# A change to a kernel

A Trainium2 kernel in raw Bass. Each change is traced through the code before it is run; then its result is given, and at the end why.

## The inputs

From the reference program:

~~~python
D_MODEL = 1024
BATCH = 1
SEQ = 512
DEPTH = 2
GRID_W = 64
CTX_LEN = 256
EPS = 1e-6
ROPE_THETA = 10000.0
Q_BLOCK = 128
A_HEADS = 8
A_NOPE = 64
A_ROPE = 32
A_V = 64
A_QK = A_NOPE + A_ROPE
KV_LORA = 256
Q_LORA = 768
A_WIDTH = A_HEADS * A_V
B_HEADS = 4
B_DK = 64
B_DV = 128
B_KW = B_HEADS * B_DK
B_WIDTH = B_HEADS * B_DV
GATE_RANK = 16
GATE_TAU = 16.0
CHUNK = 64
C_HEADS = 16
C_HD = 64
C_WIDTH = C_HEADS * C_HD
WIN_ROWS = 8
WIN_COLS = 16
EVEN_SPLITS = (Q_LORA, KV_LORA, A_ROPE, A_WIDTH, B_KW, B_KW, B_WIDTH, 2 * GATE_RANK, B_WIDTH)
EVEN_IN = sum(EVEN_SPLITS)
ODD_IN = 4 * C_WIDTH
N_EVEN = (DEPTH + 1) // 2
N_ODD = DEPTH // 2
HEAD_DIM = 64
N_HEADS_MOBA = 8
N_HEADS_DIL = 8
N_HEADS_EVEN = N_HEADS_MOBA + N_HEADS_DIL
EVEN_WIDTH = N_HEADS_EVEN * HEAD_DIM
MOBA_BLOCK = 256
MOBA_TOPK = 3
MOBA_Q_CHUNK = 32
DIL_PAIRS = ((128, 1), (512, 4), (2048, 16))
N_HEADS_DIFF = 8
DIFF_HEAD_DIM = 64
DIFF_WIDTH = N_HEADS_DIFF * 2 * DIFF_HEAD_DIM
DIFF_Q_BLOCK = 128
def setup_inputs(seed=0):
    out = dict(first_inputs(seed))
    for name, value in second_inputs(seed + 1).items():
        if name != "x":
            out[name + "_2"] = value
    return out
def setup_inputs(seed=0):
    import zlib
    import numpy as np
    out = dict(_drawn_inputs(seed))
    spreads = {}
    factors = {'norm_g': 2.777,
     'ev_q_norm': 8.0,
     'ev_w_uq': 3.455,
     'ev_kv_norm': 8.0,
     'ev_q_gain': 8.0,
     'ev_k_gain': 8.0,
     'ev_gate_b': 6.049,
     'ev_gla_norm': 5.365,
     'od_q_gain': 8.0,
     'od_k_gain': 8.0,
     'od_rpb': 8.0,
     'even_norm_2': 7.739,
     'odd_lambda_q1_2': 7.984,
     'odd_lambda_k1_2': 5.828,
     'odd_lambda_k2_2': 5.196,
     'odd_subln_2': 3.956,
     'ffn_conv_b_2': 8.0,
     'ffn_norm_2': 3.674}
    for name, (base, spread) in spreads.items():
        noise = np.random.default_rng([zlib.crc32(name.encode()), seed]).standard_normal(out[name].shape)
        drawn = base * np.exp(spread * noise) if base else spread * noise
        out[name] = jnp.asarray(drawn.astype(out[name].dtype))
    for name, factor in factors.items():
        out[name] = (out[name] * factor).astype(out[name].dtype)
    return out
~~~

## The kernel

This version passes the check below. Parts that the changes do not touch are left out, as marked.

~~~python
import math
from contextlib import ExitStack
import numpy as np
import concourse.bass as bass
from concourse import mybir
F32 = mybir.dt.float32
F32R = mybir.dt.float32r
ACT = mybir.ActivationFunctionType
ALU = mybir.AluOpType
AX = mybir.AxisListType
D, L, C = 1024, 512, 256
N = L + C
# ... lines 13 to 15 left out
FC = D_FF // 128
# ... lines 17 to 20 left out
GLR, GK, GQ, GV, QLAT, KVLAT, ZA, ZB, ROW = 0, 1, 3, 5, 9, 15, 17, 21, 25
EV_CHUNKS = 25
# ... lines 23 to 27 left out
FIRST_TILE = {}
# ... lines 29 to 35 left out
ADA_TILE = [TILES, TILES + 4, 0, 4]
# ... lines 37 to 52 left out
def program(nc, tokens, cond, weights, vec, con, gate_w, rpb, late, lam_in, out):
    ctx = ExitStack()
    with ctx:
# ... lines 56 to 62 left out
        SB = sbuf("SB", 53184 - 2 * KC * N - SLOTS * TILE)
        PS = ctx.enter_context(nc.psum_tensor("PS", [128, 8, 512], F32))
        sems = {}
        def sem(name):
            if name not in sems:
                sems[name] = ctx.enter_context(nc.semaphore(name))
            return sems[name]
# ... lines 70 to 73 left out
        def chunked(t, at, chunks, width, parts=128):
            return t[0:parts, at:at + chunks * width].rearrange("p (c n) -> p c n", c=chunks)
        def view(at, chunks, width, parts=128):
            return chunked(SB, at, chunks, width, parts)
        def hview(at, chunks, width, parts=128):
# ... lines 79 to 85 left out
        MOD = SB[:, area(96):top[0]].rearrange("p (c s) -> p c s", s=2)
# ... lines 87 to 93 left out
        BIG = (top[0] + 7) // 8 * 8
# ... lines 95 to 101 left out
        IDENT = con_("ident", 128)
# ... lines 103 to 129 left out
        PROJ = view(BIG, EV_CHUNKS + 1, N)
        TMP = BIG + (EV_CHUNKS + 1) * N
# ... lines 132 to 134 left out
        GLOG = [hview(1536 * z, 6, 256) for z in range(2)]
# ... lines 136 to 139 left out
        KTS = [view(TMP + 4608, 2, N), hview(1536, 2, N)]
# ... lines 141 to 143 left out
        def tiles(name, n, body):
# ... lines 145 to 149 left out
            def turn(eng):
                def one(i):
                    for j in range(SLOTS):
                        body(i + (head + j) // 8, (head + j) % 8, i + (g0 + head) // SLOTS, j)
                if full >= 2:
                    with eng.Fori(0, full) as i:
                        one(i)
                elif full == 1:
                    one(0)
                for t in range(head + SLOTS * full, n):
                    body(t // 8, t % 8, (g0 + t) // SLOTS, (g0 + t) % SLOTS)
# ... lines 161 to 178 left out
        def after(name):
            i = NAMES.index(name) + 1
            return evacuated(NAMES[i]) if i < len(NAMES) else tuple(ev_now)
        def wait_projected(eng, name):
            a, d = after(name)
            if a:
                eng.wait_ge(sem("evac_act"), a)
            eng.wait_ge(sem("evac_dve"), d)
# ... lines 187 to 195 left out
        def project_pe(pe, name, n, src, k, ntok, m=128, ready=None):
            a0, d0, split = ev_base[name]
            if a0:
                pe.wait_ge(sem("evac_act"), a0)
            if d0:
                pe.wait_ge(sem("evac_dve"), d0)
            banks = 8 if ntok == L else 4
            def body(q, s, rnd, slot):
                pe.wait_ge(sem(f"w_ready{slot}"), (rnd + 1) * 16)
                if not (isinstance(q, int) and 8 * q + s < banks):
                    if split == "both":
                        cnt = q * 4 + ((s // 2 - 3) if banks == 8 else ((s - 4) // 2 + 1))
                        pe.wait_ge(sem("evac_dve" if s % 2 else "evac_act"), cnt + (d0 if s % 2 else a0))
                    else:
                        pe.wait_ge(sem("evac_dve"), q * 8 + (s + 1 - banks + d0))
                for c in range(k):
                    if ready and isinstance(q, int) and 8 * q + s == 0:
                        pe.wait_ge(sem(ready[0]), ready[1] + c + 1)
                    for b, lo, hi in halves(ntok):
                        bank = s if banks == 8 else 2 * (s % 4) + b
# ... lines 216 to 219 left out
        class Modulation:
            def __init__(self, k, bank, turned_bank, row):
                self.k, self.bank, self.turned_bank, self.row = k, bank, turned_bank, row
                self.t0 = ADA_TILE[k] if k < 4 else FIRST_TILE["ada1"] + 4 * (k - 4) if k < 10 else FIRST_TILE["ada2"] + 4 * (k - 10)
                self.chunk = 4 * ADA[k]
            def pe(self, pe):
                for j in range(4):
                    t = self.t0 + j
                    if self.k < 2:
                        w = RAW[:, 4 * self.k + j, :]
                        pe.wait_ge(sem(f"raw_in{4 * self.k + j}"), 16)
                    else:
                        w = W[:, t % SLOTS, :]
                        pe.wait_ge(sem(f"w_ready{t % SLOTS}"), (t // SLOTS + 1) * 16)
                    for c in (2 * j, 2 * j + 1):
                        at = 32 * (c % 4)
                        last = pe.matmul(PS[at:at + 32, self.bank, :], COND[:, 32 * c:32 * c + 32],
                                         w[:, (c % 2) * 512:(c % 2) * 512 + 512], start=(c < 4), stop=(c >= 4))
                    last.then_inc(sem("raw_used" if self.k < 2 else "tile_used"), 1)
            def copied(self, act):
                if self.k < 2:
                    act.wait_ge(sem("raw_used"), 4 * self.k + 4)
                else:
                    act.wait_ge(sem("tile_used"), self.t0 + 4)
                act.activation(self.row, PS[:, self.bank, :], ACT.Copy).then_inc(sem("ada_copied"), 1)
            def turned(self, pe):
                pe.wait_ge(sem("ada_copied"), self.k + 1)
                if self.k == 3 or 5 <= self.k < 11:
                    pe.wait_ge(sem("mod_added"), self.k)
                for b in range(4):
                    last = pe.matmul(PS[:, self.turned_bank, 2 * b:2 * b + 2], self.row[:, b * 128:b * 128 + 128],
                                     SB[:, vec_at + VEC["sel"]:vec_at + VEC["sel"] + 2], start=True, stop=True)
                last.then_inc(sem("ada_turned"), 1)
            def added(self, v):
                v.wait_ge(sem("ada_turned"), self.k + 1)
                at = vec_at + VEC["ada_b"] + self.chunk
                v.tensor_tensor(MOD[:, self.chunk:self.chunk + 4, :], PS[:, self.turned_bank, 0:8].rearrange("p (c s) -> p c s", s=2),
                                SB[:, at:at + 4].unsqueeze(2).broadcast_to([128, 4, 2]), ALU.add).then_inc(sem("mod_added"), 1)
# ... lines 258 to 277 left out
        def late_hi_one(act, name, c):
            act.wait_ge(sem("evac_dve"), evacuated(LATE_NORMS[name][1])[1] + c + 1)
# ... lines 280 to 283 left out
        def late_squares_act(act, name):
            k = 8 * list(LATE_NORMS).index(name)
            for c in range(KC):
                act.wait_ge(sem("evac_dve"), evacuated(LATE_NORMS[name][1])[1] + c + 1)
# ... lines 288 to 290 left out
        def late_sum_dve(v, name):
            k = 8 * list(LATE_NORMS).index(name)
            c0 = norm(LATE_NORMS[name][0], 0)[1]
            for c in range(1, KC):
# ... lines 295 to 297 left out
                v.tensor_tensor(XSUM, XSQ[0] if c == 1 else XSUM, XSQ[c % 2], ALU.add).then_inc(sem("sq_taken"), 2 if c == 1 else 1)
        def late_sum_pe(pe, name):
            pe.wait_ge(sem("sq_taken"), 8 * list(LATE_NORMS).index(name) + 8)
            pe.wait_ge(sem("evac_dve"), after(LATE_NORMS[name][1])[1])
# ... lines 302 to 309 left out
        def final_squares_act(act):
            c0 = norm("n_fin", 8)[1]
            for c in range(KC):
                act.wait_ge(sem("evac_dve"), evacuated("down1")[1] + c + 1)
# ... lines 314 to 316 left out
        def final_sum_dve(v, c):
# ... lines 318 to 320 left out
            v.tensor_tensor(XSUM, XSQ[0] if c == 1 else XSUM, XSQ[c % 2], ALU.add).then_inc(sem("sq_taken"), 2 if c == 1 else 1)
        def final_sum_pe(pe):
            pe.wait_ge(sem("evac_dve"), evacuated("down1")[1] + 1)
# ... lines 324 to 329 left out
        def residual_split_dve(v, name, add):
            h0 = split_at[name][0]
            for c in range(KC + 1):
                if c < KC:
                    add(c)
                if c >= 1:
                    v.wait_ge(sem("h_hi"), h0 + c)
                    v.scalar_tensor_tensor(H_LO[:, c - 1, :], X[:, c - 1, 0:L], gain_late(name, c - 1), H_HI[:, c - 1, :].bitcast(F32),
                                           ALU.mult, ALU.subtract).then_inc(sem("h_lo"), 1)
# ... lines 339 to 388 left out
        half_at = {"ev_in": 0, "ev_out": EV_CHUNKS, "od_q": EV_CHUNKS + 8,
                   "od_out": (EV_CHUNKS + 38, EV_CHUNKS + 40), "e2_out": (EV_CHUNKS + 46, EV_CHUNKS + 48),
                   "df_out": (EV_CHUNKS + 54, EV_CHUNKS + 56)}
# ... lines 392 to 399 left out
        def first_pe(pe, t, h):
            pe.wait_ge(sem("half_lo"), 2 * t + h + 1)
            for c in range(4 * h, 4 * h + 4):
                if t == 0:
                    pe.wait_ge(sem("h_lo"), c + 1)
                hi, lo = (W_FIRST[:, t, k, c * 128:c * 128 + 128] for k in range(2))
                for b, at, end in halves(N):
                    dst = PS[:, 2 * t + b, 0:end - at]
                    pe.matmul(dst, hi, HN_HI[:, c, at:end], start=(c == 0), stop=False)
# ... lines 409 to 415 stand in the diff
                if early and 8 * q + s < 3:
                    return
                act.wait_ge(sem(f"w_ready{slot}"), (rnd + 1) * 16)
                for h in range(2):
                    if isinstance(q, int) and w0 + 8 * q + s == 0:
                        pass
                    elif h == 0:
                        act.wait_ge(sem("half_used"), q * 8 + (w0 + s))
                    else:
                        act.wait_ge(sem("tile_used"), q * 8 + (g0 + s))
                    act.activation(W_HALF[:, h, 0, :], W[:, slot, h * 512:h * 512 + 512], ACT.Copy)\
                       .then_inc(sem("half_hi"), 1)
                if early and 8 * q + s == 3:
                    take(0, 0)
# ... lines 430 to 436 stand in the diff
                for h in range(2):
                    if name == "ev_in" and isinstance(q, int) and 8 * q + s < 3:
                        first_lo(g, 8 * q + s, h)
                        continue
                    g.wait_ge(sem("half_hi"), q * 16 + (2 * (w0 + s) + h + 1))
# ... lines 442 to 448 stand in the diff
                pe.wait_ge(sem("evac_act"), a0)
                pe.wait_ge(sem("evac_dve"), d0)
            banks = 8 if ntok == L else 4
            def body(q, s, rnd, slot):
                if name == "ev_in" and isinstance(q, int) and 8 * q + s < 3:
                    first_pe(pe, 8 * q + s, 1)
                    return
                if not (isinstance(q, int) and 8 * q + s < banks):
                    cnt = q * 4 + ((s // 2 - 3) if banks == 8 else ((s - 4) // 2 + 1))
                    pe.wait_ge(sem("evac_dve" if s % 2 else "evac_act"), cnt + (d0 if s % 2 else a0))
                for h in range(2):
                    pe.wait_ge(sem("half_lo"), q * 16 + (2 * (w0 + s) + h + 1))
                    for c in range(4 * h, 4 * h + 4):
                        if first is not None and isinstance(q, int) and 8 * q + s == 0:
                            pe.wait_ge(sem("h_lo"), first + c + 1)
                        hi, lo = (W_HALF[:, h, k, (c % 4) * 128:(c % 4) * 128 + 128] for k in range(2))
                        for b, at, end in halves(ntok):
                            dst = PS[:, s if banks == 8 else 2 * (s % 4) + b, 0:end - at]
                            pe.matmul(dst, hi, HN_HI[:, c, at:end], start=(c == 0), stop=False)
# ... lines 468 to 473 stand in the diff
            pe.wait_ge(sem("w_low"), low0 + 2)
            for k in range(KC + 1):
                for t in range(2):
# ... lines 477 to 479 left out
                    if c == 0:
                        pe.wait_ge(sem("evac_dve"), banks_free + t + 1)
# ... lines 482 to 489 left out
        def project_split_pe(pe, name):
# ... lines 491 to 493 left out
            pe.wait_ge(sem("evac_act"), a0)
            def body(q, s, rnd, slot):
                t = 8 * q + s if isinstance(q, int) else None
# ... lines 497 to 503 left out
                pe.wait_ge(sem("evac_dve"), q * 8 + (s - 7 + d0))
# ... lines 505 to 513 left out
        def result(s, ntok, m=128):
# ... lines 515 to 517 left out
        def evac_act(act, name, n, dst, ntok, m=128):
            g0 = FIRST_TILE[name]
            def body(q, s, rnd, slot):
                if s % 2 == 0:
                    act.wait_ge(sem("tile_used"), q * 8 + (g0 + s + 1))
                    act.activation(dst[:, q * 8 + s, 0:ntok], result(s, ntok, m), ACT.Copy)\
                       .then_inc(sem("evac_act"), 1)
            tiles(name, n, body)(act)
        def evac_dve(v, name, n, dst, ntok, m=128):
            g0 = FIRST_TILE[name]
            def body(q, s, rnd, slot):
                if s % 2:
# ... lines 530 to 533 left out
                    v.tensor_copy(dst[:, q * 8 + s, 0:ntok], result(s, ntok, m)).then_inc(sem("evac_dve"), 1)
            tiles(name, n, body)(v)
        def residual_one(v, name, ntok, gate):
            g0 = FIRST_TILE[name]
            def add(t):
# ... lines 539 to 546 left out
                last.then_inc(sem("evac_dve"), 1)
# ... lines 548 to 562 left out
        def norm_act(act, name, src, sq, chunks, ntok, width, eps, rs, ready):
# ... lines 564 to 566 left out
            for c in range(chunks):
                if not callable(ready):
                    act.wait_ge(sem("evac_dve"), evacuated(ready)[1] + c + 1)
                act.activation(sq[:, c, 0:ntok], src[:, c, 0:ntok], ACT.Square).then_inc(sem("squared"), 1)
            act.wait_ge(sem("summed"), i + 1)
            act.activation(rs, result(0, ntok), ACT.Ln, bias=EPSV[:, eps:eps + 1], scale=1.0 / width).then_inc(sem("rs_log"), 1)
            act.wait_ge(sem("rs_log"), i + 1)
            act.activation(rs, rs, ACT.Exp, scale=-0.5).then_inc(sem("rs_ready"), 1)
        def norm_some_pe(pe, name, sq, some, chunks, ntok, at=0):
# ... lines 576 to 598 left out
        class Projected:
# ... lines 600 to 616 left out
            def pe(self, pe, att):
                pe.wait_ge(sem("evac_act"), after(self.prev)[0])
                first_two_pe(pe, self.name, self.d0 - 8)
                for t in range(2, 24):
# ... lines 621 to 635 left out
                    if t < 16:
                        if t < 6:
                            pe.wait_ge(sem("evac_dve"), self.d0 - 7 + t)
                        else:
                            pe.wait_ge(sem("qk_raw"), self.raw0 + t - 5)
                        for c in range(KC):
                            whi, wlo = hi[:, c * 128:c * 128 + 128], lo[:, c * 128:c * 128 + 128]
                            dst = PS[:, t % 6, :]
# ... lines 644 to 647 left out
                    else:
                        half, pair = (t - 16) // 4, (t - 16) % 4
                        for c in range(2):
                            for tb in range(4):
# ... lines 652 to 658 left out
                                dst = PS[:, self.value_bank(half, tb), :]
                                hhi, hlo = (x[:, 2 * pair + c, tb * 128:tb * 128 + 128] for x in (H_HI, H_LO))
                                first, end = pair == 0 and c == 0, pair == 3 and c == 1
# ... lines 662 to 675 left out
            def act(self, act, output, att):
                for t in range(0 if self.early else 4, 26):
# ... lines 678 to 708 left out
                    if k in (19, 23):
                        half = (k - 16) // 4
# ... lines 711 to 715 left out
                        for tb in range(4):
                            if tb < 3:
                                act.wait_ge(sem("v_ready"), 6 * self.k + 3 * half + tb + 1)
# ... lines 719 to 727 left out
            def turned(self, v, r):
# ... lines 729 to 732 left out
                v.tensor_tensor(self.T1[:, r % 2, :], x, self.CS, ALU.mult).then_inc(sem("qk_cos"), 1)
                v.wait_ge(sem("qk_turned"), self.turn0 + r + 1)
                v.tensor_tensor(self.T2[:, r % 2, :], PS[:, 6 + r % 2, :], self.SN, ALU.mult).then_inc(sem("qk_sin"), 1)
# ... lines 736 to 835 left out
        class Latent:
# ... lines 837 to 857 left out
            def bank(self, u):
# ... lines 859 to 1111 left out
        class Window:
# ... lines 1113 to 1147 left out
                    eng.wait_ge(sem("evac_dve"), self.d0 + u // 2 + 1)
                else:
                    eng.wait_ge(sem("evac_act"), self.a0 + u // 2 + 1)
            def value_out(self, eng, k):
                if k % 2:
                    eng.wait_ge(sem("evac_dve"), self.vd0 + k // 2 + 1)
                else:
                    eng.wait_ge(sem("evac_act"), self.va0 + k // 2 + 1)
# ... lines 1156 to 1190 left out
            def out_pe(self, pe):
                for t in range(8):
                    if t >= 4:
                        pe.wait_ge(sem("evac_dve"), self.d_ev + t - 3)
                    for h in range(2):
                        pe.wait_ge(sem("half_lo"), 2 * (self.gate0 + t) + h + 1)
                        for c in range(4 * h, 4 * h + 4):
# ... lines 1198 to 1200 left out
                            for b, at, end in halves(N):
                                dst = PS[:, 2 * (t % 4) + b, 0:end - at]
# ... lines 1203 to 1207 left out
                pe.wait_ge(sem("evac_dve"), self.d_ev + 6)
# ... lines 1209 to 1215 left out
                pe.wait_ge(sem("evac_dve"), self.d_ev + 7)
# ... lines 1217 to 1231 left out
            def unit_pe(self, pe, u):
# ... lines 1233 to 1235 left out
                    pe.wait_ge(sem("evac_dve"), self.d_ev + 8)
# ... lines 1237 to 1240 left out
                for h in range(2):
                    pe.wait_ge(sem("half_lo"), 2 * (self.w0 + u) - 4 + h + 1)
                    for c in range(4 * h, 4 * h + 4):
                        hi, lo = (W_HALF[:, h, k, (c % 4) * 128:(c % 4) * 128 + 128] for k in range(2))
                        for b, at, end in halves(self.tokens(u)):
                            dst = PS[:, self.banks(u)[b], 0:end - at]
# ... lines 1247 to 1260 left out
            def values_pe(self, pe):
                for i in range(8):
                    for h in range(2):
                        pe.wait_ge(sem("half_lo"), 2 * (self.w0 + 24 + i) - 4 + h + 1)
                        c = 2 * (i % 4) + h
                        for b in range(6):
                            bank = (6 * (i // 4) + b) % 8
# ... lines 1268 to 1303 left out
                act.wait_ge(sem("evac_dve"), self.d_ev + c + 1)
# ... lines 1305 to 1333 left out
            def square(self, act, n):
                x, ntok, _, _, _ = self.head(n)
# ... lines 1336 to 1339 left out
            def factor(self, act, n):
                _, ntok, _, eps, scale = self.head(n)
# ... lines 1342 to 1348 left out
            def take(self, act, u):
                self.done(act, u)
                act.activation(self.out(u), self.ps(u), ACT.Copy).then_inc(sem("evac_act"), 1)
            def take_value(self, eng, copy, k):
                half, b = divmod(k, 6)
# ... lines 1354 to 1377 left out
                            self.take_value(act, lambda o, i: act.activation(o, i, ACT.Copy), k).then_inc(sem("evac_act"), 1)
                for k in range(6, 12, 2):
                    self.take_value(act, lambda o, i: act.activation(o, i, ACT.Copy), k).then_inc(sem("evac_act"), 1)
            def out_dve(self, v):
                self.split_lo(v, 7)
                add = residual_one(v, "ev_out", N, lambda t, b: MOD[:, 16 + t, b:b + 1])
# ... lines 1384 to 1389 left out
                        v.wait_ge(sem("evac_dve"), self.d_ev + t + 1)
# ... lines 1391 to 1420 left out
            def dve(self, v):
                for u in range(25):
                    if u % 2 and u < 24:
                        self.done(v, u)
                        v.tensor_copy(self.out(u), self.ps(u)).then_inc(sem("evac_dve"), 1)
                    if 4 <= u < 20:
                        x, ntok, gain, _, _ = self.head(u - 4)
# ... lines 1428 to 1430 left out
                    self.take_value(v, lambda o, i: v.tensor_copy(o, i), k).then_inc(sem("evac_dve"), 1)
# ... lines 1432 to 1448 left out
                eng.wait_ge(sem("evac_act"), a)
                eng.wait_ge(sem("evac_dve"), d)
                eng.wait_ge(sem("ho_normed"), 16)
        class Pairs:
# ... lines 1453 to 1492 left out
            def bank(self, s, a):
# ... lines 1494 to 1712 left out
        class Differences(Pairs):
# ... lines 1714 to 1798 left out
            def blend(self, v, s):
# ... lines 1800 to 1803 left out
                v.scalar_tensor_tensor(r, self.small(16, s, 0), NLAM, self.small(32, s, 1), ALU.mult, ALU.mult).then_inc(sem("df_ratio"), 1)
                v.wait_ge(sem("df_ratio"), s + 1)
                v.scalar_tensor_tensor(self.p(s, 0), self.p(s, 1), r, self.p(s, 0), ALU.mult, ALU.add).then_inc(sem("df_blended"), 1)
            def dve(self, v):
                for s in range(self.S + self.lag + 4):
                    if s < self.S:
                        self.masked(v, s)
                    if 0 <= s - 1 < self.S:
                        self.blend(v, s - 1)
                        if s - 1 in self.final:
# ... lines 1814 to 1817 left out
                            v.scalar_tensor_tensor(ATS[:, 48 + 4 * (u % 2):52 + 4 * (u % 2)], ATS[:, at:at + 4], 128 * DIFF_EPS,
                                                   ATS[:, at:at + 4], ALU.mult, ALU.mult).then_inc(sem("df_levelled"), 1)
                    if s - self.lag - 3 in self.final:
                        u = self.final.index(s - self.lag - 3)
                        v.wait_ge(sem("df_rs"), u + 1)
                        v.scalar_tensor_tensor(self.dest(self.units[u][0]), PS[:, 6 + u % 2, :], vec_("subln"), self.RT,
                                               ALU.mult, ALU.mult).then_inc(sem("at_out"), 1)
# ... lines 1825 to 1887 left out
        RS = SB[:, BIG + 11264:BIG + 11264 + N]
        def gain_mod(layer):
            return lambda c, b: MG[:, 8 * layer + c, b:b + 1]
        def gain_vec(name, off=0):
# ... lines 1892 to 1898 stand in the diff
        GLA_FIRST = [all(c[2] != b for c in GLA_ORDER[:m]) for m, (_, _, b) in enumerate(GLA_ORDER)]
        DECAYS = [STAT[:, 32:56], STAT[:, 0:24]]
        GWB = SB[0:33, TMP:TMP + 512]
        KD_RAW = OT[:, :, 0:384]
        block = ctx.enter_context(nc.Block())
        @block.sync
        def _(sp):
# ... lines 1906 to 1915 left out
            for s in range(SLOTS):
                sp.wait_ge(sem("tile_used"), s + 1)
                sp.dma_start(W[:, s, :], weights[SLOTS + s]).then_inc(sem(f"w_ready{s}"), 16)
                if s == 1:
                    sp.dma_start(SB[:, con_at:con_at + NCON], con).then_inc(sem("con_in"), 16)
                    sp.dma_start(GWB, gate_w).then_inc(sem("con_in"), 16)
# ... lines 1922 to 1964 left out
        def _(g):
# ... lines 1966 to 1974 left out
            split_halves_pool(g, "ev_in", EV_CHUNKS)
            g.wait_ge(sem("con_in"), 32)
# ... lines 1977 to 1984 left out
        def _(pe):
# ... lines 1986 to 1997 left out
            first_pe(pe, 0, 0)
            START_MOD[2].turned(pe)
            START_MOD[3].pe(pe)
# ... lines 2001 to 2013 stand in the diff
                if u >= 2:
                    pe.wait_ge(sem("gla_turned"), u - 1)
# ... lines 2016 to 2052 stand in the diff
                pe.wait_ge(sem("states"), 2 * m + 1)
                if m >= 1:
                    pe.wait_ge(sem("gla_out"), m)
                for p in range(2):
# ... lines 2057 to 2060 left out
                    for k in range(2):
                        half = k if z == 0 else 1 - k
                        for r in range(2):
                            at = p * 128 + half * 64
                            last = pe.matmul(PS[:, 2 + r, at:at + 64],
                                             ST[64 * r:64 * r + 64, 3 * z + (2 * n + k) % 3, p * 128:p * 128 + 128],
                                             QTS[z][64 * r:64 * r + 64, p, b * 128 + half * 64:b * 128 + half * 64 + 64],
                                             start=False, stop=(k == 1))
                last.then_inc(sem("gla_o"), 1)
            for m, (z, n, b) in enumerate(GLA_ORDER):
                pe.wait_ge(sem("gla_qk"), 1 if z == 0 else 2 if n < 3 else 3)
                if m >= 1:
# ... lines 2073 to 2079 stand in the diff
                if m == 0:
                    pe.wait_ge(sem("exp_b"), 2)
                    pe.wait_ge(sem("st_zero"), 1)
                else:
                    pe.wait_ge(sem("states"), 2 * m)
# ... lines 2085 to 2091 stand in the diff
                if m >= 1:
                    outputs(m - 1)
                if m - 1 in MOD_STEPS:
                    GLA_MOD[MOD_STEPS.index(m - 1)].turned(pe)
                if m in MOD_STEPS:
                    GLA_MOD[MOD_STEPS.index(m)].pe(pe)
# ... lines 2098 to 2108 left out
            def ffn_pe(l):
                project_split_pe(pe, f"up{l}")
                d0 = ev_base[f"up{l}"][1]
                def body(q, s, rnd, slot):
                    t = 8 * q + s
                    first, end = t == 0, t == FC - 1
# ... lines 2115 to 2119 left out
                    for n in [4, 5, 6, 7, 0, 1, 2, 3] if first else range(8):
                        if first:
                            pe.wait_ge(sem("evac_dve"), d0 + 36 + (n + 4) % 8 + 1)
                        for u in together:
                            hi, lo = (down_w(l, u)[:, k, n * 128:n * 128 + 128] for k in range(2))
                            ghi, glo = down_g(l, u)
                            pe.matmul(PS[:, n, :], hi, ghi, start=first, stop=False)
# ... lines 2127 to 2142 left out
        def _(act):
# ... lines 2144 to 2178 left out
            def take_ev(q, s):
                if s % 2 == 0:
                    if isinstance(q, int) and 8 * q + s < 3:
                        act.wait_ge(sem("ev_early"), s + 1)
# ... lines 2183 to 2197 stand in the diff
                qt, kt = (t[z].rearrange("p c n -> p (c n)") for t in (QTS, KTS))
                act.wait_ge(sem("gate_b"), z + 1)
                if z == 0:
                    act.activation(qt, SB_, ACT.Exp)
                    act.activation(kt, SB_, ACT.Exp, scale=-1.0)
                    act.activation(DECAYS[z], SB_[:, at:1536:64], ACT.Exp).then_inc(sem("exp_b"), 1)
                    act.wait_ge(sem("gate_d"), z + 1)
                    act.activation(KDECS[z].rearrange("p b n -> p (b n)"), SD, ACT.Exp).then_inc(sem("exp_d"), 1)
                else:
                    act.activation(qt, SB_, ACT.Exp)
                    act.activation(DECAYS[z], SB_[:, at:1536:64], ACT.Exp)
                    act.wait_ge(sem("gate_d"), z + 1)
                    act.activation(kt, SB_, ACT.Exp, scale=-1.0).then_inc(sem("exp_b"), 1)
                    act.activation(KD_RAW, SD.rearrange("p (c n) -> p c n", c=4), ACT.Exp).then_inc(sem("exp_d"), 1)
            for m, (z, n, b) in enumerate(GLA_ORDER):
                if m == 0:
                    GLA_MOD[0].copied(act)
# ... lines 2215 to 2217 left out
                        act.wait_ge(sem("gla_kd"), 3)
# ... lines 2219 to 2224 left out
                if m == 0:
                    GLA_MOD[1].copied(act)
                if m < 8:
                    last = act.activation(PROJ[:, ZA + m, :], PROJ[:, ZA + m, :], ACT.Silu)
# ... lines 2229 to 2246 left out
            def ffn_act(l):
                def body(q, s):
                    act.wait_ge(sem("evac_dve"), q * 8 + (ev_base[f"up{l}"][1] + s + 1))
# ... lines 2250 to 2289 left out
        def _(v):
            chain = Chain(v, "dve_chain")
            v.wait_ge(sem("vec_in"), 16)
            def gain_of(l, lo, n):
                at = vec_at + VEC["norm_g"] + 8 * l + lo
                return v.scalar_tensor_tensor(MG[:, 8 * l + lo:8 * l + lo + n, :], MOD[:, 24 * l + 8 + lo:24 * l + 8 + lo + n, :], 1.0,
                                              SB[:, at:at + n].unsqueeze(2).broadcast_to([128, n, 2]), ALU.add, ALU.mult)
            for n, (a, b) in enumerate([(0, 1), (2, 3), (0, 2), (4, 5), (0, 4), (6, 7), (0, 6)]):
# ... lines 2298 to 2300 left out
                v.tensor_tensor(H[:, a, :], H[:, a, :], H[:, b, :], ALU.add).then_inc(sem("sq_added"), 1)
            v.wait_ge(sem("rs_ready"), 1)
            for part in range(2):
                for c in range(4 * part, 4 * part + 4):
                    v.tensor_tensor(H[:, c, :], X[:, c, :], RS0, ALU.mult).then_inc(sem("normed"), 1)
# ... lines 2306 to 2310 left out
                for c in range(4 * part, 4 * part + 5):
                    if c < 4 * part + 4:
                        v.wait_ge(sem("normed"), c + 1)
                        v.tensor_scalar(H[:, c, L:N], H[:, c, L:N], MG[:, c, 1:2], MOD[:, c, 1:2], ALU.mult, ALU.add)\
                         .then_inc(sem("ctx_shifted"), 1)
                    if c > 4 * part:
                        v.wait_ge(sem("h_hi"), c)
                        v.tensor_tensor(HN_LO[:, c - 1, :], H[:, c - 1, :], HN_HI[:, c - 1, :].bitcast(F32), ALU.subtract)\
                         .then_inc(sem("h_lo"), 1)
# ... lines 2320 to 2342 stand in the diff
                v.scalar_tensor_tensor(q, q, 0.125, PROJ[:, GQ:GQ + 2, lo:hi], ALU.mult, ALU.mult)
                v.tensor_tensor(k, k, PROJ[:, GK:GK + 2, lo:hi], ALU.mult).then_inc(sem("gla_qk"), 1)
                v.wait_ge(sem("exp_d"), z + 1)
                kd, kt = (t.rearrange("p b n -> p (b n)")[:, 2 * lo:2 * hi] for t in (KDECS[z], KTM))
                if z == 0:
                    v.tensor_tensor(kd, kd, kt, ALU.mult).then_inc(sem("gla_kd"), 1)
                else:
                    kd, kt = (t.rearrange("p (c n) -> p c n", c=2) for t in (kd, kt))
                    v.tensor_tensor(kd, KD_RAW[:, lo // 192:hi // 192, :], kt, ALU.mult).then_inc(sem("gla_kd"), 1)
            def add_out(m):
# ... lines 2353 to 2355 left out
                for r in range(2):
                    o = OT[:, r:4:2, b * 128:b * 128 + 128]
                    last = v.tensor_tensor(o, o, PS[:, 2 + r, 0:256].rearrange("p (h n) -> p h n", h=2), ALU.add)
                last.then_inc(sem("gla_out"), 1)
            for m, (z, n, b) in enumerate(GLA_ORDER):
                if m == 0:
                    scaled_qk(0, 0, N)
                if m == 1:
                    scaled_qk(1, N // 2, N)
                v.wait_ge(sem("att_raw"), m + 1)
                if m >= 2:
# ... lines 2367 to 2373 stand in the diff
                v.wait_ge(sem("updates"), m + 1)
                for k in range(2):
                    s = 2 * n + k
                    half = k if z == 0 else 1 - k
                    if m == 0 and k == 0:
                        v.wait_ge(sem("st_zero"), 1)
                    else:
                        v.wait_ge(sem("states"), 2 * m + k)
                    for p in range(2):
# ... lines 2383 to 2389 stand in the diff
                if m >= 1 and not GLA_FIRST[m - 1]:
                    add_out(m - 1)
                if m - 1 in MOD_STEPS:
                    GLA_MOD[MOD_STEPS.index(m - 1)].added(v)
# ... lines 2394 to 2408 left out
            def ffn_dve(l):
                name = f"up{l}"
                g0, d0, w0 = FIRST_TILE[name], ev_base[name][1], split_at[name][1]
                def conv(q, s):
                    if isinstance(q, int):
# ... lines 2414 to 2418 left out
                    v.scalar_tensor_tensor(a[:, 1:L], u[:, 0:L - 1], w1, a[:, 1:L], ALU.mult, ALU.add)\
                     .then_inc(sem("conv_mid"), 1)
                    v.wait_ge(sem("conv_mid"), q * 8 + (44 * l + s + 1))
                    v.scalar_tensor_tensor(a[:, 2:L], u[:, 0:L - 2], w0, a[:, 2:L], ALU.mult, ALU.add)\
                     .then_inc(sem("conved"), 1)
                    if s % 2:
                        v.wait_ge(sem("conved"), q * 8 + (44 * l + s + 1))
                        v.wait_ge(sem("gate_silu"), q * 4 + (FC * l + s // 2 + 1))
                        v.tensor_tensor(G[:, q * 4 + s // 2, :], a, SG[:, (s // 2) % 2, :], ALU.mult).then_inc(sem("acted"), 1)
# ... lines 2428 to 2432 left out
                def scaled(q, s):
# ... lines 2434 to 2436 left out
                    v.tensor_tensor(pieces(UT[:, s % 2, :]), pieces(PS[:, s, :]), XRS, ALU.mult).then_inc(sem("evac_dve"), 1)
# ... lines 2438 to 2465 left out
            def down_one(l):
                def add(n):
# ... lines 2468 to 2471 left out
                    v.tensor_tensor(X[:, n, 0:L], PS[:, n, :], X[:, n, 0:L], ALU.add).then_inc(sem("evac_dve"), 1)
# ... lines 2473 to 2477 left out
            v.tensor_reduce(STAT[:, 26:28], P2[:, 0:2, :], AX.X, ALU.add).then_inc(sem("lam_dots"), 1)
# ... lines 2479 to 2509 left out
    for z, (inc, strict) in enumerate([(m <= l, m > l), (m >= l, m < l)]):
# ... lines 2511 to 2518 left out
        for half in range(2):
# ... lines 2520 to 2536 left out
    at = 0
# ... lines 2538 to 2548 left out
def kernel(**inputs):
# ... lines 2550 to 2560 left out
    at = np.cumsum([0, 768, 256, 32, 512, 256, 256, 512, 32, 512])
# ... lines 2562 to 2567 left out
    for k, part_at in enumerate(ADA):
        first = ADA_TILE[k] if k < 4 else FIRST_TILE["ada1"] + 4 * (k - 4) if k < 10 else FIRST_TILE["ada2"] + 4 * (k - 10)
# ... lines 2570 to 2576 left out
    dst = weights[FIRST_TILE["ukv"]:FIRST_TILE["ukv"] + 3].reshape(3, 128, 2, 512)
# ... lines 2578 to 2628 left out
    for at, qs, ks in [(0, (0, 7), (0, 1, 6, 7)), (512, (1, 2), (0, 1, 2, 3))]:
# ... lines 2630 to 2651 left out
~~~

## The check

Each version is built for the chip and then run in the instruction-level simulator with its race detector on. The run must end, and the outputs must be finite and agree with the reference within bounds. A version can fail by a data race, a semaphore race, a deadlock, NaN or inf, wrong values, a read of memory that it has not written, or a refusal by the build. The simulator fills memory that was never written with NaN and refuses most reads of bytes that still belong to an earlier tile.

## Change 1, to the kernel above

~~~diff
--- before.py
+++ after.py
@@ -409,7 +409,7 @@
                     pe.matmul(dst, hi, HN_LO[:, c, at:end], start=False, stop=False)
                     last = pe.matmul(dst, lo, HN_HI[:, c, at:end], start=False, stop=(c == KC - 1))
             last.then_inc(sem("ev_early" if h else "half_used"), 1)
-        def split_halves_act(act, name, n, take):
+        def split_halves_act(act, name, n, take, last=True):
             g0, w0 = FIRST_TILE[name], half_at[name]
             def body(q, s, rnd, slot):
                 early = name == "ev_in" and isinstance(q, int)
@@ -430,7 +430,8 @@
                 if not (isinstance(q, int) and 8 * q + s == 0):
                     take(q if s else q - 1, (s - 1) % 8)
             tiles(name, n, body)(act)
-            take((n - 1) // 8, (n - 1) % 8)
+            if last:
+                take((n - 1) // 8, (n - 1) % 8)
         def split_halves_pool(g, name, n):
             w0 = half_at[name]
             def body(q, s, rnd, slot):
@@ -442,7 +443,7 @@
                     g.tensor_tensor(W_HALF[:, h, 1, :], W[:, slot, h * 512:h * 512 + 512],
                                     W_HALF[:, h, 0, :].bitcast(F32), ALU.subtract).then_inc(sem("half_lo"), 1)
             tiles(name, n, body)(g)
-        def project_halves_pe(pe, name, n, ntok, first=None):
+        def project_halves_pe(pe, name, n, ntok, first=None, midway=None):
             a0, d0, split = ev_base[name]
             w0 = half_at[name]
             if a0:
@@ -468,6 +469,8 @@
                             pe.matmul(dst, hi, HN_LO[:, c, at:end], start=False, stop=False)
                             last = pe.matmul(dst, lo, HN_HI[:, c, at:end], start=False, stop=(c == KC - 1))
                     last.then_inc(sem("tile_used" if h else "half_used"), 1)
+                    if midway and h == 0 and isinstance(q, int) and 8 * q + s == n - 1:
+                        midway()
             tiles(name, n, body)(pe)
         def first_two_pe(pe, name, banks_free):
             h0, low0 = split_at[name][0], low_at[name]
@@ -1892,7 +1895,7 @@
             aps = [vec_(name, off + c) for c in range(8 if name not in ("q_norm", "kv_norm") else (6 if name == "q_norm" else 2))]
             return lambda c, b: aps[c]
         START_MOD = [Modulation(k, (6, 7, 6, 6)[k], (0, 1, 7, 7)[k], SB[:, BIG + 512 * (k % 2):BIG + 512 * (k % 2) + 512]) for k in range(4)]
-        GLA_MOD = [Modulation(4 + k, 6, 1, PROJ[:, ROW, 0:512]) for k in range(6)]
+        GLA_MOD = [Modulation(4 + k, 7, 1, PROJ[:, ROW, 0:512]) for k in range(6)]
         MOD_STEPS = (0, 1, 2, 4, 6, 8)
         LATE_MOD = [Modulation(10 + k, 2, 3 + 2 * k, SB[:, BIG:BIG + 512]) for k in range(2)]
         GLA_ORDER = [(z, n, [[4, 5, 0, 1, 2, 3], [5, 4, 3, 2, 1, 0]][z][n]) for n in range(6) for z in range(2)]
@@ -2001,13 +2004,10 @@
             START_MOD[3].turned(pe)
             first_pe(pe, 1, 0)
             first_pe(pe, 2, 0)
-            project_halves_pe(pe, "ev_in", EV_CHUNKS, N)
-            pe.wait_ge(sem("con_in"), 32)
-            pe.wait_ge(sem("gate_one"), 1)
             GR = PROJ[:, GLR, :]
             def logits(z):
                 for b in range(6):
-                    last = pe.matmul(PS[:, (4, 1)[z] + b // 2, (b % 2) * 256:(b % 2) * 256 + 256], GR[0:33, b * 128:b * 128 + 128],
+                    last = pe.matmul(PS[:, (5, 1)[z] + b // 2, (b % 2) * 256:(b % 2) * 256 + 256], GR[0:33, b * 128:b * 128 + 128],
                                      GWB[:, 256 * z:256 * z + 256], start=True, stop=True)
                 last.then_inc(sem("logits"), 1)
             def turn(u):
@@ -2016,37 +2016,43 @@
                 for k in range(4):
                     blk = PROJ[:, GV + k, u * 128:u * 128 + 128] if u < 6 else \
                         PROJ[:, GK + k % 2, (2 * (u - 6) + k // 2) * 128:(2 * (u - 6) + k // 2) * 128 + 128]
-                    last = pe.transpose(PS[:, (7, 0)[u % 2], k * 128:k * 128 + 128], blk, IDENT)
+                    last = pe.transpose(PS[:, (4, 0)[u % 2], k * 128:k * 128 + 128], blk, IDENT)
                 last.then_inc(sem("gla_turn"), 1)
-            pe.wait_ge(sem("evac_act"), after("ev_in")[0] - 1)
-            pe.wait_ge(sem("evac_dve"), after("ev_in")[1])
-            logits(0)
-            turn(0)
-            wait_projected(pe, "ev_in")
-            for u in range(1, 4):
-                turn(u)
-            logits(1)
-            for u in range(4, 9):
-                turn(u)
-            pe.wait_ge(sem("gla_turned"), 9)
-            for z in range(2):
-                pe.wait_ge(sem("gates"), z + 1)
-                if z:
-                    pe.wait_ge(sem("exp_b"), 1)
+            def first_logits():
+                pe.wait_ge(sem("con_in"), 32)
+                pe.wait_ge(sem("gate_one"), 1)
+                pe.wait_ge(sem("evac_act"), after("ev_in")[0] - 1)
+                pe.wait_ge(sem("evac_dve"), after("ev_in")[1])
+                logits(0)
+            def inclusive(z):
                 for b in range(6):
                     for c in range(2):
                         at = 768 * c + 128 * b
-                        last = pe.matmul(PS[:, 4 + at // 512, at % 512:at % 512 + 128], GLOG[z][:, b, 128 * c:128 * c + 128],
+                        last = pe.matmul(PS[:, 5 + at // 512, at % 512:at % 512 + 128], GLOG[z][:, b, 128 * c:128 * c + 128],
                                          con_("tri", 128, 128 * z), start=True, stop=True)
                 last.then_inc(sem("gate_b"), 1)
-                if z:
-                    pe.wait_ge(sem("exp_d"), 1)
-                else:
-                    pe.wait_ge(sem("gates"), 2)
+            def strict(z):
                 for b in range(6):
                     last = pe.matmul(PS[:, 1 + b // 2, (b % 2) * 256:(b % 2) * 256 + 256], con_("strict", 128, 128 * z),
                                      GLOG[z][:, b, :], start=True, stop=True)
                 last.then_inc(sem("gate_d"), 1)
+            project_halves_pe(pe, "ev_in", EV_CHUNKS, N, midway=first_logits)
+            turn(0)
+            wait_projected(pe, "ev_in")
+            logits(1)
+            pe.wait_ge(sem("gates"), 1)
+            inclusive(0)
+            for u in range(1, 5):
+                turn(u)
+            pe.wait_ge(sem("gates"), 2)
+            strict(0)
+            for u in range(5, 9):
+                turn(u)
+            pe.wait_ge(sem("exp_b"), 1)
+            inclusive(1)
+            pe.wait_ge(sem("exp_d"), 1)
+            strict(1)
+            pe.wait_ge(sem("gla_turned"), 9)
             def outputs(m):
                 z, n, b = GLA_ORDER[m]
                 pe.wait_ge(sem("att_kept"), m + 1)
@@ -2073,7 +2079,7 @@
                     pe.wait_ge(sem("att_kept"), m)
                 for h in range(4):
                     p, r = divmod(h, 2)
-                    last = pe.matmul(PS[:, (0, 7)[r], p * 128:p * 128 + 128], KTS[z][64 * r:64 * r + 64, p, b * 128:b * 128 + 128],
+                    last = pe.matmul(PS[:, (0, 4)[r], p * 128:p * 128 + 128], KTS[z][64 * r:64 * r + 64, p, b * 128:b * 128 + 128],
                                      QTS[z][64 * r:64 * r + 64, p, b * 128:b * 128 + 128], start=True, stop=True)
                 last.then_inc(sem("att_raw"), 1)
                 pe.wait_ge(sem("gla_kd"), 1 if z == 0 else 2 if n < 3 else 3)
@@ -2085,7 +2091,7 @@
                 for k in range(2):
                     for h in range(4):
                         p, r = divmod(h, 2)
-                        last = pe.matmul(PS[64 * r:64 * r + 64, 4 + k, p * 128:p * 128 + 128],
+                        last = pe.matmul(PS[64 * r:64 * r + 64, 5 + k, p * 128:p * 128 + 128],
                                          KDECS[z][64 * k:64 * k + 64, b, h * 64:h * 64 + 64],
                                          GVT[64 * k:64 * k + 64, b, h * 128:h * 128 + 128], start=True, stop=True)
                 last.then_inc(sem("updates"), 1)
@@ -2183,15 +2189,17 @@
                     else:
                         act.wait_ge(sem("tile_used"), q * 8 + (FIRST_TILE["ev_in"] + s + 1))
                     act.activation(PROJ[:, q * 8 + s, :], result(s, N), ACT.Copy).then_inc(sem("evac_act"), 1)
-            split_halves_act(act, "ev_in", EV_CHUNKS, take_ev)
+            split_halves_act(act, "ev_in", EV_CHUNKS, take_ev, last=False)
             for z in range(2):
                 act.wait_ge(sem("logits"), z + 1)
                 G6 = GLOG[z].rearrange("p b n -> p (b n)")
-                bank = (4, 1)[z]
+                bank = (5, 1)[z]
                 chain.link(act.activation(G6, PS[:, bank:bank + 3, :].rearrange("p b n -> p (b n)"), ACT.Abs))
                 chain.link(act.activation(G6, G6, ACT.Exp, scale=-1.0))
                 act.activation(G6, G6, ACT.Ln, bias=1.0).then_inc(sem("softplus"), 1)
-            SB_ = PS[:, 4:7, :].rearrange("p b n -> p (b n)")
+                if z == 0:
+                    take_ev((EV_CHUNKS - 1) // 8, (EV_CHUNKS - 1) % 8)
+            SB_ = PS[:, 5:8, :].rearrange("p b n -> p (b n)")
             SD = PS[:, 1:4, :].rearrange("p b n -> p (b n)")
             for z in range(2):
                 at = 63 if z == 0 else 0
@@ -2320,23 +2328,24 @@
             v.wait_ge(sem("evac_act"), 1)
             v.memset(PROJ[32:33, GLR, :], 1.0).then_inc(sem("gate_one"), 1)
             evac_dve(v, "ev_in", EV_CHUNKS, PROJ, N)
-            wait_projected(v, "ev_in")
             v.wait_ge(sem("con_in"), 32)
             def gates(z):
-                bank = (4, 1)[z]
+                bank = (5, 1)[z]
                 v.wait_ge(sem("softplus"), z + 1)
                 G6 = GLOG[z].rearrange("p b n -> p (b n)")
                 v.scalar_tensor_tensor(G6, PS[:, bank:bank + 3, :].rearrange("p b n -> p (b n)"), 0.0, G6, ALU.min, ALU.subtract)\
                  .then_inc(sem("gates"), 1)
+            gates(0)
             for u in range(9):
                 v.wait_ge(sem("gla_turn"), u + 1)
                 dst = GVT[:, u, :] if u < 6 else KTM[:, 2 * (u - 6):2 * (u - 6) + 2, :].rearrange("p b n -> p (b n)")
-                v.tensor_copy(dst, PS[:, (7, 0)[u % 2], :]).then_inc(sem("gla_turned"), 1)
-                if u == 3:
-                    gates(0)
+                v.tensor_copy(dst, PS[:, (4, 0)[u % 2], :]).then_inc(sem("gla_turned"), 1)
+                if u == 2:
+                    gates(1)
+            v.wait_ge(sem("gla_turned"), 9)
+            wait_projected(v, "ev_in")
             v.memset(ST[:, 0, :], 0.0)
             v.memset(ST[:, 3, :], 0.0).then_inc(sem("st_zero"), 1)
-            gates(1)
             def scaled_qk(z, lo, hi):
                 v.wait_ge(sem("exp_b"), z + 1)
                 q, k = (t[z][:, :, lo:hi] for t in (QTS, KTS))
@@ -2367,7 +2376,7 @@
                     v.wait_ge(sem("gla_o"), m - 1)
                 for r in range(2):
                     last = v.scalar_tensor_tensor(ATT[:, m % 2, 256 * r:256 * r + 256].rearrange("p (h n) -> p h n", h=2),
-                                                  PS[:, (0, 7)[r], 0:256].rearrange("p (h n) -> p h n", h=2), 3e38,
+                                                  PS[:, (0, 4)[r], 0:256].rearrange("p (h n) -> p h n", h=2), 3e38,
                                                   con_("keep", 128, 128 * z).unsqueeze(1).broadcast_to([128, 2, 128]),
                                                   ALU.min, ALU.mult)
                 last.then_inc(sem("att_kept"), 1)
@@ -2383,7 +2392,7 @@
                         at = 12 * p + 2 * b + half
                         last = v.scalar_tensor_tensor(ST[:, 3 * z + (s + 1) % 3, p * 128:p * 128 + 128],
                                                       ST[:, 3 * z + s % 3, p * 128:p * 128 + 128], DECAYS[z][:, at:at + 1],
-                                                      PS[:, 4 + half, p * 128:p * 128 + 128], ALU.mult, ALU.add)
+                                                      PS[:, 5 + half, p * 128:p * 128 + 128], ALU.mult, ALU.add)
                     last.then_inc(sem("states"), 1)
                 if m == 1:
                     scaled_qk(1, 0, N // 2)
~~~

### Trace

1. The hunks, in order.
- `split_halves_act` gains `last=True`, which gates the trailing `take((n - 1) // 8, (n - 1) % 8)`.
- `project_halves_pe` gains `midway`, called after the h == 0 half of tile n-1.
- `GLA_MOD` moves from PSUM bank 6 to bank 7.
- PE: `logits(0)` moves from banks 4-6 to 5-7 and runs inside `first_logits`. Even turns go from bank 7 to 4. `inclusive` goes to 5-7, `strict` stays on 1-3, and the turns are interleaved with both.
- PE: attention goes from (0, 7) to (0, 4), and updates from 4, 5 to 5, 6.
- ACT: tile 24 is evacuated after the first softplus, and `SB_` becomes banks 5-7.
- DVE: `gates(0)` comes before the turn copies and `gates(1)` after copy u == 2. `wait_projected` moves, a wait on `gla_turned` 9 is added, and the banks follow the PE.

2. Is `midway` ever called? It needs an integer q with 8q+s == 24. `turn` advances q by one per SLOTS tiles, so SLOTS is 8. Tile 24 lies in a symbolic loop only if the head leaves a multiple of 8 out of 25, that is head 1 or 9. The head's lines are left out. ACT waits for `tile_used` at g0+t+1 on tile t. The count there is 8 from modulations 2 and 3 plus t-2, because tiles 0-2 signal `ev_early`. So g0 = 5, and tile 3 is on slot 0. The W ring's turn therefore starts at head 3 or 11, and tile 24 falls in the plain `for t in range(head + SLOTS * full, n)`. It is called once.

3. Can `first_logits` hang? PE at tile 24, after h = 0, waits for `evac_act` >= after-1. The even tiles 0..24 make 13 evacuations, so 12 means through tile 22. ACT takes tile t-1 within body t, so tile 22 was taken in body 23, and body 24 takes only odd tile 23, which is nothing. Both `half_hi` increments of tile 24 precede ACT's `act.wait_ge(sem("logits"), 1)`, and the second waits only for tile 23. The 12 odd tiles on `evac_dve` depend on no later ACT work, and `gate_one` precedes them on DVE. After the logits, PE does h = 1, whose `half_lo` needs only Pool and the `half_hi` already given. ACT then reaches `take_ev(3, 0)`, which waits for that tile's `tile_used`. No cycle.

4. Are the logits' banks free? At N = 768 tile t uses `2 * (s % 4) + b`: tile 24 has 0 and 1, tile 21 has 2 and 3, tile 22 has 4 and 5, tile 23 has 6 and 7. Logits write 5, 6, 7, whose readers are covered by the two waits. Tile 24's groups stay open in banks 0 and 1 meanwhile. The Trainium skill says a starting matmul clears written bits only over its own bank and quadrants, so the sums there survive.

5. Does ACT overwrite PE's operands? `GLOG[0]` is `hview(0, 6, 256)`, columns 0..1535 of the H area, while PE still runs h = 1 of tile 24. If HN_HI or HN_LO lives in that area, those columns are chunks 0 and 1 of width 768. The remaining half reads `range(4 * h, 4 * h + 4)`, chunks 4-7. Chunks 0-3 were read by matmuls ahead of the logits, and the skill says matmuls complete in program order, so the increment on the last logits matmul covers them. `GLOG[1]`, chunks 2 and 3, is written only after logits 2, which follows all of tile 24.

6. Turns. `turn(0)` writes bank 4 (tile 22, evacuated) and reads PROJ chunks 5-8, covered by the waits in `first_logits`. `wait_projected` then asks for `evac_act` 13, which frees banks 0 and 1 for `logits(1)` (1-3) and `turn(1)` (0). From u = 2 each turn waits for `gla_turned` u-1, the copy two turns earlier from the same bank: u = 2 waits 1, u = 4 waits 3, u = 8 waits 7.

7. Interleaved engines. DVE runs gates(0), copies 0, 1, 2, gates(1), copies 3..8. gates(0) needs softplus 1, which ACT emits before it takes tile 24. gates(1) needs softplus 2, from logits 2, issued before PE's `gates` 1 wait. `turn(4)` waits for three copies, which precede gates(1). PE's `gates` 2 wait is then met, and `turn(5)` waits for four copies, the fourth following gates(1). The order closes.

8. Banks 5-7 and 1-3 on reuse. `inclusive(0)` reaches 5 + 1408 // 512 = 7. Its wait on `gates` 1 covers DVE's read, and DVE's own wait on softplus covers ACT's. `strict(0)` follows `gates` 2 in the same way. `inclusive(1)` waits for `exp_b` 1, the last z = 0 read of `SB_`. `strict(1)` waits for `exp_d` 1, ACT's read of `SD`. ACT needs gate_d 1 before exp_d 1, and `strict(0)` precedes both.

9. What did the old wait on `gla_turned` 9 before `inclusive(0)` protect? ACT may now write QTS[0], KTS[0] and KDECS[0] while turns 1-8 read PROJ GV and GK and DVE fills GVT and KTM. `KTS[0]` is at TMP+4608, past PROJ. The placement of QTS, KDECS, GVT and KTM is left out, so overlap with chunks 1-8 cannot be excluded; no printed line shows one. GWB sits at TMP, but its last reader `logits(1)` precedes gate_b 1. KD_RAW is written after gate_d 2, which follows turn 8 on PE.

10. The GLA loop. Attention uses banks 0 and 4, last used by turns 7 and 8 and freed by the wait on `gla_turned` 9. Updates use 5 and 6 and the modulation 7; at m = 0 they follow `exp_b` 2, the last read of `SB_`. DVE reads `PS[:, 5 + half, ...]` and `PS[:, (0, 4)[r], ...]`, matching PE. `copied` reads `self.bank`, so 7 follows by itself. Outputs keep 2 and 3, the turned rows 1. Eight banks, no overlap.

11. The removed waits. DVE's `wait_projected` is still ahead of `scaled_qk`, and the copies' data is covered through `gla_turn`. The new self-wait on `gla_turned` 9 orders KTM's writes with DVE's later read of them. PROJ[24] is written late by ACT, and `wait_projected` counts it through evac_act 13. Later phases' bank use is left out. PE has met ada_copied for every `GLA_MOD` by m = 9, so bank 7 is quiet at the loop's end.

12. Nothing printed leads to a failure. The riskiest access is ACT's `GLOG[0]` write beside the unfinished tile 24, closed by `range(4 * h, 4 * h + 4)` reading chunks 4-7. What remains is hidden aliasing of the exponentials' outputs with turn operands. A pass is forecast.

Verdict before the run: it passes the check (chance of passing: 80 in 100).

### Result

The version passed the check. It also gave the right result on a Trainium2 chip.

## Why change 1 passed

A near version failed with a data race:

~~~text
RaceCondition: Single-core race (core 0)
READ(SB) without proper synchronization with prior op WRITE(SB) which is DVE instruction #60, but this READ is only synchronized with DVE instructions through #59.
Prior Instruction I-15905 : DVE TensorCopy wait:S[gla_turn]>=8 out=[dt.float32@SB_set+24112:[[32704, 128], [1, 512]]] in=[dt.float32@PS_set:[[4096, 128], [1, 512]]]  update:S[gla_turned]++1
Current Instruction I-15916 : DVE TensorTensor wait:S[exp_d]>=1 out=[dt.float32@SB_set+25136:[[32704, 128], [1, 1536]]] in=[dt.float32@SB_set+25136:[[32704, 128], [1, 1536]], dt.float32@SB_set+23600:[[32704, 128], [1, 1536]]] op=AluOpType.mult  update:S[gla_kd]++1
~~~

From that version to this one:

~~~diff
--- before.py
+++ after.py
@@ -2343,4 +2343,5 @@
                 if u == 2:
                     gates(1)
+            v.wait_ge(sem("gla_turned"), 9)
             wait_projected(v, "ev_in")
             v.memset(ST[:, 0, :], 0.0)
~~~

The order could most easily have broken between DVE's own copies into KTM and its later multiply in `scaled_qk`. Before the change, the PE wait `pe.wait_ge(sem("gla_turned"), 9)` stood ahead of the gate matmuls; it now follows `strict(1)`. Through `gate_b` and `exp_b` it made all nine copies complete before `v.wait_ge(sem("exp_b"), z + 1)` let DVE read KTM. After the change, `inclusive(0)` and `strict(0)` run before `turn(5)`, so `exp_b` 1 and `exp_d` 1 no longer carry that fact.

The added `v.wait_ge(sem("gla_turned"), 9)` on DVE restores it. The near version lacks only this line. Its message pairs I-15905, the u = 7 copy (`gla_turn` >= 8, out at 24112), with I-15916, whose second input covers 23600 to 25135. DVE #59 is the u = 6 copy. It is ordered because the u = 8 copy waits for `turn(8)`, which waited for `gla_turned` 7. The u = 8 copy is likely exposed as well; the message names only one pair.

The deciding rule is in the message and in the Vector engine page of the Trainium skill: program order does not make a read after a write on one engine safe; a semaphore wait does.

The trace in hindsight. The forecast was right. Step 11 decided it: "The new self-wait on `gla_turned` 9 orders KTM's writes". Step 9 asked what the old PE wait protected and missed this DVE order. Step 12 ranked `GLOG[0]` riskiest, though that aliasing rests on left-out lines.

Step 2 holds in "head 1 or 9": head 17 would also leave 8 of 25, but that is one turn, which `elif full == 1` runs as `one(0)` with plain integers.

The message's addresses close part of step 9's doubt: KTM is 23600 to 25135 and KDECS[0] is 25136 to 26671, so they do not overlap. The passing run with its race detector settles the remaining aliasing for the simulator; steps 2, 5 and 9 rested on left-out lines.

To carry over. When a wait on one engine is moved later past matmuls whose semaphores reach other engines, list every read that relied on it through that chain, including a DVE read of DVE's own earlier copies, and find the wait that now orders each.
